# A change to a kernel

A Trainium2 kernel in Tile. Each change is traced through the code before it is run; then its result is given, and at the end why.

## The inputs

From the reference program:

~~~python
D_MODEL = 1024
BATCH = 1
SEQ = 256
DEPTH = 1
SSM_EXPAND = 2
D_INNER = SSM_EXPAND * D_MODEL
SSM_HEAD_DIM = 64
SSM_HEADS = D_INNER // SSM_HEAD_DIM
SSM_GROUPS = 4
D_STATE = 128
CONV_WIDTH = 4
SSD_CHUNK = 128
CONV_DIM = D_INNER + 2 * SSM_GROUPS * D_STATE
ATTN_HEADS = 16
KV_HEADS = 4
HEAD_DIM = 64
WINDOW = 128
N_EXPERTS = 32
TOP_K = 4
D_FF = D_MODEL
SWIGLU_LIMIT = 7.0
SWIGLU_ALPHA = 1.702
MOE_BLOCK = 256
N_BRANCHES = 2
LN_EPS = 1e-5
RMS_EPS = 1e-5
DEEPNORM_ALPHA = (2 * DEPTH) ** 0.25
DEEPNORM_BETA = (8 * DEPTH) ** -0.25
IN_SPLITS = (D_INNER, CONV_DIM, SSM_HEADS, ATTN_HEADS * HEAD_DIM, KV_HEADS * HEAD_DIM, KV_HEADS * HEAD_DIM, N_BRANCHES * D_MODEL)
IN_DIM = sum(IN_SPLITS)
V_SPLIT_INDEX = 5
kernel_name = 'hybrid_ssd_swa_moe_deepnorm'
~~~

The reference program's inputs, by name, type and shape:

~~~text
x: float32 [1, 256, 1024]
w_in: float32 [1, 1024, 8736]
conv_w: float32 [1, 4, 3072]
conv_b: float32 [1, 3072]
dt_bias: float32 [1, 32]
a_log: float32 [1, 32]
d_skip: float32 [1, 32]
ssm_norm_w: float32 [1, 2048]
w_ssm_out: float32 [1, 2048, 1024]
attn_sinks: float32 [1, 16]
w_attn_out: float32 [1, 1024, 1024]
b_gates: float32 [1, 2048]
w_mix_out: float32 [1, 1024, 1024]
ln1_g: float32 [1, 1024]
ln1_b: float32 [1, 1024]
w_router: float32 [1, 1024, 32]
b_router: float32 [1, 32]
w_gate_up: float32 [1, 32, 1024, 2048]
b_gate_up: float32 [1, 32, 2048]
w_down: float32 [1, 32, 1024, 1024]
b_down: float32 [1, 32, 1024]
ln2_g: float32 [1, 1024]
ln2_b: float32 [1, 1024]
~~~

## The kernel

This version passes the check below.

~~~python
import math
from contextlib import ExitStack
import concourse.bass as bass
import concourse.tile as tile
from concourse import mybir
from concourse._compat import with_exitstack
F = mybir.dt.float32
R = mybir.dt.float32r
I32 = mybir.dt.int32
AF = mybir.ActivationFunctionType
OP = mybir.AluOpType
AX = mybir.AxisListType
P = 128
D = 1024
NT = 256
KD = D // P
DI = 2048
NH = 32
NG = 4
NE = 32
CAP = 64
ALPHA = 2.0 ** 0.25
OFF_Z, OFF_XBC, OFF_DT, OFF_Q, OFF_K, OFF_V, OFF_G = 0, 2048, 5120, 5152, 6176, 6432, 6688
NEG = -1.0e30
NPAIR = 10
AH = 9
EXP_LN = "natural_log_exp_and_others"
EXP_TANH = "exp_and_others"
SILU = "silu_and_others"
OVER, AL = 27, 7
BIAS = 12 * 18 + 4
DT, DD, DE = 2, 4, 2
D3 = 4
L1 = 2
LG, LS = 1, 1
R1, R2 = 2.0, 2.0
SIDE = {"bank": 4, "xe": 1, "w4": 4}
TB = {"w1": 4, "w2": 3, "w4": 4}
@with_exitstack
def hybrid_layer(ctx, tc, x, w_in, conv_w, conv_b, dt_bias, a_log, d_skip, norm_w, w_ssm_out,
                 sinks, w_attn_out, b_gates, w_mix, ln1_g, ln1_b, w_router, b_router,
                 w_gate_up, b_gate_up, w_down, b_down, ln2_g, ln2_b, out, cap=CAP):
    nc = tc.nc
    ctx.enter_context(tc.manual_schedule())
    const = ctx.enter_context(tc.tile_pool(name="const", bufs=1))
    gran = ctx.enter_context(tc.tile_pool(name="gran", bufs=NPAIR))
    dram = ctx.enter_context(tc.tile_pool(name="dram", bufs=1, space=bass.MemoryType.DRAM))
    lone = ctx.enter_context(tc.tile_pool(name="lone", bufs=1))
    psum = ctx.enter_context(tc.tile_pool(name="psum", bufs=8, space=bass.MemoryType.PSUM))
    def ptile(name, dt=F):
        return gran.tile([P, 4096], dt, name=name, tag="g")
    def pair(name, dt=F):
        t = ptile(name, dt)
        return t[:, 0:2048], t[:, 2048:4096]
    def bank(name):
        return psum.tile([P, 512], F, name=name, tag="bank")
    def act(o, i, func=AF.Copy, **kw):
        return nc.scalar.activation(o, i, func, **kw)
    def tt(o, a, b, op):
        return nc.vector.tensor_tensor(o, a, b, op=op)
    def ts(o, a, s1, s2, op0, op1=None):
        if op1 is None:
            return nc.vector.tensor_scalar(o, a, s1, None, op0=op0)
        return nc.vector.tensor_scalar(o, a, s1, s2, op0=op0, op1=op1)
    def stt(o, a, s, b, op0, op1, **kw):
        return nc.vector.scalar_tensor_tensor(o, a, s, b, op0=op0, op1=op1, **kw)
    def mm(o, l, r, start, stop):
        return nc.tensor.matmul(o, l, r, start=start, stop=stop)
    def rows(ap, n, off=0):
        return bass.AP(tensor=ap.tensor, offset=ap.offset + off, ap=[[0, P], [1, n]])
    def sub_lo(lo, src, hi):
        tt(lo, src, hi.bitcast(F), OP.subtract)
    stream = []
    def add(ap, b):
        stream.append((ap, b))
    def w_cols(w, k0, nk, c0, nb):
        return w[0, k0 * P:(k0 + nk) * P, c0:c0 + nb].rearrange("(k p) n -> p k n", p=P)
    st = {"dma": 0, "split": 0, "la": 1}
    raws, splits = {}, {}
    single = lone.tile([P, 2048], F, name="single")
    ring = pair("ring")
    early, used, turn_ = {}, [-1, -1], [0]
    def load_raw(i, t):
        ap, nb = stream[i]
        t3 = t.rearrange("p (k n) -> p k n", n=nb)
        nk = 2048 // nb // len(halves(i))
        for k in range(len(halves(i))):
            nc.sync.dma_start(t3[:, k * nk:k * nk + nk], ap[:, k * nk:k * nk + nk])
        raws[i] = t
    def prefetch_raw():
        while st["dma"] < S_E:
            i = st["dma"]
            if i not in early:
                if used[turn_[0]] >= st["split"]:
                    break
                load_raw(i, ring[turn_[0]])
                used[turn_[0]] = i
                turn_[0] ^= 1
            st["dma"] += 1
    def load_early(*idx):
        for i, t in zip(idx, pair("ring")):
            early[i] = t
            load_raw(i, t)
    moe = [0]
    def prefetch(upto):
        while moe[0] < min(upto, len(stream) - S_E):
            m = moe[0]
            ap, nb = stream[S_E + m]
            t = ptile(f"w{m}").rearrange("p (k n) -> p k n", n=nb)
            last = S_E + m == len(stream) - 1
            for ks in (slice(0, 2), slice(2, 3), slice(3, 4)) if last else (slice(0, 4096 // nb),):
                nc.sync.dma_start(t[:, ks], ap[:, ks])
            raws[S_E + m] = t
            moe[0] += 1
    def halves(i):
        return [slice(0, 1024), slice(1024, 2048)] if i == 0 else [slice(0, 2048)]
    clock, due = [0], {}
    def later(d, fn):
        due.setdefault(clock[0] + d, []).append(fn)
    def run_due():
        for t in sorted(t for t in due if t <= clock[0]):
            for fn in due.pop(t):
                fn()
    def weights(i):
        prefetch_raw()
        split_ahead(i)
        prefetch_raw()
        nb = stream[i][1]
        return tuple(t.rearrange("p (k n) -> p k n", n=nb) for t in splits.pop(i))
    def expert_weights(n):
        m = n // 2
        prefetch(m + 1 + st["ahead"])
        t = raws[S_E + m]
        nk = t.shape[1] // 2
        return t[:, nk * (n % 2):nk * (n % 2) + nk].rearrange("p k (h n) -> p (k h) n", n=1024)
    def split_ahead(i):
        new = []
        while st["split"] <= min(i + st["la"], S_E - 1) and st["split"] in raws:
            j = st["split"]
            raw = raws.pop(j)
            hi, lo = pair(f"w{j}", R)
            for hs in halves(j):
                act(hi[:, hs], raw[:, hs])
                new.append((lo[:, hs], raw[:, hs], hi[:, hs]))
            splits[j] = (hi, lo)
            st["split"] += 1
        run_due()
        for lo, raw, hi in new:
            sub_lo(lo, raw, hi)
    def add_in(off, n):
        for j in range(n):
            add(w_cols(w_in, 0, 8, off + 256 * j, 256), 256)
    ORDER = ([("k", 0), ("v", 0)] + [("c", j) for j in (8, 9, 10, 11)]
             + [x_ for j in range(4) for x_ in (("q", j), ("c", 2 * j), ("c", 2 * j + 1))]
             + [("z", j) for j in range(4)] + [("g", j) for j in range(8)])
    for kind, j in ORDER:
        if kind == "z":
            for kh in range(2):
                add(w_cols(w_in, 4 * kh, 4, OFF_Z + 512 * j, 512), 512)
        else:
            off = {"c": OFF_XBC, "q": OFF_Q, "k": OFF_K, "v": OFF_V, "g": OFF_G}[kind]
            add(w_cols(w_in, 0, 8, off + 256 * j, 256), 256)
    S_AO = len(stream)
    for j in range(4):
        add(w_cols(w_attn_out, 0, 8, 256 * j, 256), 256)
    S_SO = len(stream)
    for j in range(4):
        for kh in range(2):
            add(w_cols(w_ssm_out, 8 * kh, 8, 256 * j, 256), 256)
    S_MIX = len(stream)
    for hf in range(2):
        for kh in range(2):
            add(w_cols(w_mix, 4 * kh, 4, 512 * hf, 512), 512)
    S_E = len(stream)
    slots = []
    for e in range(NE + 1):
        for kp in range(4 if e < NE else 0):
            slots.extend(("u", e, 2 * kp + j) for j in range(2))
            add(w_gate_up[0, e, 256 * kp:256 * (kp + 1)].rearrange("(p j) n -> p j n", j=2), 2048)
        for kp in range(2 if e else 0):
            slots.extend(("d", e - 1, 2 * kp + j) for j in range(2))
            add(w_down[0, e - 1, 512 * kp:512 * (kp + 1)].rearrange("(p j) n -> p j n", j=4), 1024)
    front = ExitStack()
    work = front.enter_context(tc.tile_pool(name="work", bufs=2))
    def w1(shape, name, dt=F):
        return work.tile(shape, dt, name=name, tag="w1", bufs=TB["w1"])
    def w2(shape, name):
        return work.tile(shape, F, name=name, tag="w2", bufs=TB["w2"])
    def w4(shape, name):
        return work.tile(shape, F, name=name, tag="w4", bufs=TB["w4"])
    def sm(name, n=64, dt=F):
        return work.tile([P, n], dt, name=name, bufs=1)
    def s64(name, shape=(P, 64), dt=F):
        return work.tile(list(shape), dt, name=name, tag="s64", bufs=6)
    xn3 = single.rearrange("p (c d) -> p c d", d=D)
    for c in range(2):
        nc.sync.dma_start(xn3[:, c], x[0, c * P:(c + 1) * P])
    for _ in range(2):
        prefetch_raw()
    wdt = w1([P, KD, 32], "wdt")
    nc.sync.dma_start(wdt, w_in[0, :, OFF_DT:OFF_DT + 32].rearrange("(k p) n -> p k n", p=P))
    cnat = w1([P, P], "cnat")
    nc.sync.dma_start(cnat[0:96], conv_w[0].rearrange("t (b p) -> (t b) p", p=P))
    nc.sync.dma_start(cnat[96:120], conv_b[0].rearrange("(b p) -> b p", p=P))
    dtb = work.tile([32, 1], F, name="dtb", bufs=1)
    nc.sync.dma_start(dtb, dt_bias[0].rearrange("(p o) -> p o", o=1))
    alog = sm("alog", 32)
    nc.sync.dma_start(alog, rows(a_log, 32))
    dsk = sm("dsk", 32)
    nc.sync.dma_start(dsk, rows(d_skip, 32))
    snk = sm("snk", 16)
    nc.sync.dma_start(snk, rows(sinks, 16))
    gnat = w2([16, P], "gnat")
    nc.sync.dma_start(gnat, b_gates[0].rearrange("(b p) -> b p", p=P))
    nc.scalar.preload_act_table_set(EXP_TANH)
    jp = w1([P, P], "jp")
    nc.gpsimd.iota(jp, pattern=[[1, P]], base=0, channel_multiplier=-1,
                   allow_small_or_imprecise_dtypes=True)
    ident = const.tile([P, P], F, name="ident")
    ts(ident, jp, 0.0, None, OP.is_equal)
    tle = sm("tle", P)
    ts(tle, jp, 0.0, None, OP.is_ge)
    tgt = sm("tgt", P)
    ts(tgt, jp, 0.0, None, OP.is_lt)
    slt = const.tile([P, P], F, name="slt")
    ts(slt, jp, 0.0, None, OP.is_gt)
    msk = sm("msk", 2 * P)
    ts(msk[:, 0:P], slt, NEG, None, OP.mult)
    ts(msk[:, P:2 * P], slt, 1.0, -NEG, OP.subtract, OP.mult)
    io64 = const.tile([P, 2, 64], F, name="io64")
    nc.gpsimd.iota(io64, pattern=[[0, 2], [1, 64]], base=0, channel_multiplier=0,
                   allow_small_or_imprecise_dtypes=True)
    if cap < 64:
        nc.vector.memset(io64[:, :, cap:], -5.0)
    xh, xl = (t.rearrange("p (k t) -> p k t", t=NT) for t in pair("x", R))
    xb = [bank(f"xt{kk}").rearrange("p (k c t) -> p k c t", k=2, c=2) for kk in range(4)]
    for kk in range(4):
        for k2 in range(2):
            nc.tensor.transpose(xb[kk][:, k2, 0], xn3[:, 0, (2 * kk + k2) * P:(2 * kk + k2 + 1) * P], ident)
    for kk in range(4):
        for k2 in range(2):
            nc.tensor.transpose(xb[kk][:, k2, 1], xn3[:, 1, (2 * kk + k2) * P:(2 * kk + k2 + 1) * P], ident)
        v = xb[kk].rearrange("p k c t -> p k (c t)")
        act(xh[:, 2 * kk:2 * kk + 2], v)
        sub_lo(xl[:, 2 * kk:2 * kk + 2], v, xh[:, 2 * kk:2 * kk + 2])
    tasks = []
    owed, pend = [0.0], [False]
    left = dict(SIDE)
    def need(d, when=None, **n):
        return clock[0] + d, when, n
    def done(**n):
        for k, v in n.items():
            left[k] += v
    def start(d, *gens):
        later(d, lambda: tasks.extend((t, next(t)) for t in gens))
    def advance():
        for i, (t, (at_, when, n)) in enumerate(tasks):
            if at_ > clock[0] or any(left[k] < v for k, v in n.items()) or (when and not when()):
                continue
            del tasks[i]
            for k, v in n.items():
                left[k] -= v
            try:
                tasks.insert(i, (t, next(t)))
            except StopIteration:
                pass
            return True
        return False
    def tick(end):
        clock[0] += 1
        if end:
            pend[0] = True
        else:
            run_due()
            side()
    def side():
        owed[0] = min(owed[0] + st.get("rate", 0), 4)
        while owed[0] >= 1 and advance():
            owed[0] -= 1
    def mm3(o, hi, lo, s, ah, al, first=True, last=True):
        for k in range(8):
            mm(o, hi[:, k, s], ah[:, k], first and k == 0, False)
            mm(o, hi[:, k, s], al[:, k], False, False)
        for k in range(8):
            mm(o, lo[:, k, s], ah[:, k], False, last and k == 7)
    nxt = [0]
    def take():
        nxt[0] += 1
        w = weights(nxt[0] - 1)
        if pend[0]:
            pend[0] = False
            side()
        return w
    def wstat(evac, delay=1):
        hi, lo = take()
        for b in range(2):
            o = bank("ws")[:, 0:NT]
            mm3(o, hi, lo, slice(b * P, (b + 1) * P), xh, xl)
            if delay:
                later(delay, lambda b=b, o=o: evac(b, o))
            else:
                evac(b, o)
            tick(b == 1)
    dtv, av, nega = sm("dtv"), sm("av"), sm("nega", 32)
    dtv3 = dtv.rearrange("p (c h) -> p c h", c=2)
    ccol = sm("ccol", 144)
    gcol = ccol[:, 128:144]
    dtT = w1([32, NT], "dtT")
    wdth, wdtl = w1([P, KD, 32], "wdth", R), w1([P, KD, 32], "wdtl", R)
    def dt_parts():
        act(wdth, wdt)
        sub_lo(wdtl, wdt, wdth)
    def dt_product():
        pdt = bank("pdt")
        for k in range(8):
            mm(pdt[0:32, 0:NT], wdth[:, k], xh[:, k], k == 0, False)
            mm(pdt[0:32, 0:NT], wdth[:, k], xl[:, k], False, False)
            mm(pdt[0:32, 0:NT], wdtl[:, k], xh[:, k], False, k == 7)
        pc = bank("pc")
        nc.tensor.transpose(pc[:, 0:120], cnat[0:120], ident[0:120, 0:120])
        nc.tensor.transpose(pc[:, 128:144], gnat, ident[0:16, 0:16])
        act(ccol[:, 0:120], pc[:, 0:120], scale=0.5)
        act(gcol, pc[:, 128:144], scale=0.5)
        ts(dtT, pdt[0:32, 0:NT], dtb[:, 0:1], None, OP.add)
    def dt_chain():
        pdn = bank("pdn")
        for c in range(2):
            nc.tensor.transpose(pdn[:, 32 * c:32 * c + 32], dtT[:, c * P:(c + 1) * P], ident[0:32, 0:32])
        dtr = s64("dtr")
        act(dtr, pdn[:, 0:64])
        u = s64("sp_u")
        act(u, dtr, AF.Abs)
        act(u, u, AF.Exp, scale=-1.0)
        act(nega, alog, AF.Exp)
        den = s64("sp_d")
        ts(den, u, 2.0, None, OP.add)
        nc.vector.reciprocal(den, den)
        s_ = s64("sp_s")
        tt(s_, u, den, OP.mult)
        s2 = s64("sp_s2")
        tt(s2, s_, s_, OP.mult)
        q_ = s64("sp_q")
        ts(q_, s2, 1.0 / 17.0, None, OP.mult)
        for n in (15, 13, 11, 9, 7, 5, 3):
            stt(q_, q_, 1.0 / n, s2, OP.add, OP.mult)
        stt(q_, q_, 1.0, s_, OP.add, OP.mult)
        ts(dtv, dtr, 0.0, None, OP.max)
        stt(dtv, q_, 2.0, dtv, OP.mult, OP.add)
        stt(av.rearrange("p (c h) -> p c h", c=2), dtv3, -1.0,
            nega[:, None, :].to_broadcast([P, 2, 32]), OP.mult, OP.mult)
    sz = pair("sz")
    BC = sz[1].rearrange("p (s g t) -> p s g t", s=2, g=4)
    qT, cb_t = pair("qcb")
    qT = qT.rearrange("p (b t) -> p b t", t=NT)
    xs = pair("xs")
    xd = pair("xd")
    def conv_block(blk, ps, dst):
        a = w1([P, NT], "cacc")
        w = [ccol[:, 24 * t + blk:24 * t + blk + 1] for t in range(4)]
        act(a, ps, AF.Identity, scale=w[3], bias=ccol[:, 96 + blk:97 + blk])
        def taps():
            for t in (2, 1, 0):
                n = NT - (3 - t)
                stt(a[:, 3 - t:], ps[:, 0:n], w[t], a[:, 3 - t:], OP.mult, OP.add)
        later(1, taps)
        later(2, lambda: act(dst, a, AF.Tanh))
        later(3, lambda: stt(dst, dst, 1.0, a, OP.add, OP.mult))
    def x_natural(j, xc):
        for c in range(2):
            pb = bank(f"xb{j}_{c}")
            for b in range(2):
                nc.tensor.transpose(pb[:, b * P:(b + 1) * P], xc[:, b, c * P:(c + 1) * P], ident)
            pv4 = pb[:, 0:256].rearrange("p (h d) -> p h d", d=64)
            hs = slice(4 * j, 4 * j + 4)
            cs = slice(256 * j, 256 * j + 256)
            tt(xs[c][:, cs].rearrange("p (h d) -> p h d", d=64), pv4,
               dtv3[:, c, hs].unsqueeze(2).to_broadcast([P, 4, 64]), OP.mult)
            tt(xd[c][:, cs].rearrange("p (h d) -> p h d", d=64), pv4,
               dsk[:, hs].unsqueeze(2).to_broadcast([P, 4, 64]), OP.mult)
    def conv(j):
        xc = w2([P, 2, NT], "xc") if j < 8 else None
        def ev(b, ps):
            if j >= 8:
                s, g = divmod(2 * j + b - 16, 4)
                conv_block(2 * j + b, ps, BC[:, s, g])
            else:
                conv_block(2 * j + b, ps, xc[:, b])
                if b:
                    later(5, lambda: x_natural(j, xc))
        wstat(ev, 0)
    cb_t = cb_t.rearrange("p (s g t) -> p s g t", s=4, g=4)
    Bn, cbm, c1 = cb_t[:, 0], [cb_t[:, 1], cb_t[:, 2]], cb_t[:, 3]
    eac, dte = sm("eac", 32), sm("dte", 32)
    ready = set()
    def prep():
        for c in range(2):
            yield need(1, bank=1)
            cs = slice(c * P, (c + 1) * P)
            pb = bank(f"cb{c}").rearrange("p (g t) -> p g t", g=4)
            for g in range(4):
                mm(pb[:, g], BC[:, 0, g, cs], BC[:, 1, g, cs], True, True)
            tt(cbm[c], pb, tle[:, None, :].to_broadcast([P, 4, P]), OP.mult)
            done(bank=1)
        yield need(1, bank=1)
        pb = bank("bnat").rearrange("p (g t) -> p g t", g=4)
        for g in range(4):
            nc.tensor.transpose(pb[:, g], BC[:, 0, g, 0:P], ident)
        act(Bn, pb)
        act(c1, BC[:, 1, :, P:2 * P])
        done(bank=1)
    acn = sm("acn")
    accd = dram.tile([64, P], F, name="accd")
    def decays():
        pa = bank("pacum")
        for c in range(2):
            mm(pa[:, 32 * c:32 * c + 32], tle, av[:, 32 * c:32 * c + 32], True, True)
        mm(pa[:, 64:96], tgt, av[:, 0:32], True, True)
        act(acn, pa[:, 0:64])
        act(eac, pa[:, 32:64], AF.Exp)
        act(dte, pa[:, 64:96], AF.Exp)
    def decay_rows():
        pr = bank("acT")
        nc.tensor.transpose(pr[0:64, 0:P], acn, ident)
        acT = w1([64, P], "acT")
        act(acT, pr[0:64, 0:P])
        nc.scalar.dma_start(accd, acT)
    def ssd(c, g):
        gcs = slice(512 * g, 512 * g + 512)
        yield need(0, w4=1, xe=1 - c)
        E = w4([P, 8, P], "E")
        r = 32 * c + 8 * g
        nc.gpsimd.dma_start(E, accd[r:r + 8].unsqueeze(0).to_broadcast([P, 8, P]))
        if c == 0:
            xe = w2([P, 512], "xe")
            nc.gpsimd.tensor_tensor(xe.rearrange("p (h d) -> p h d", d=64),
                                    xs[0][:, gcs].rearrange("p (h d) -> p h d", d=64),
                                    dte[:, 8 * g:8 * g + 8].unsqueeze(2).to_broadcast([P, 8, 64]), op=OP.mult)
        yield need(DE)
        for h in range(8):
            ts(E[:, h], E[:, h], acn[:, r + h:r + h + 1], 0.0, OP.subtract, OP.min)
        later(1, lambda: act(E, E, AF.Exp))
        later(2, lambda: tt(E, E, cbm[c][:, g, None, :].to_broadcast([P, 8, P]), OP.mult))
        yield need(1, (lambda: g in ready) if c else None, bank=1)
        if c == 0:
            pst = bank(f"st{g}")
            mm(pst, Bn[:, g], xe, True, True)
        else:
            po = bank(f"yo{g}")
            mm(po, c1[:, g], xs[0][:, gcs], True, True)
            def ev():
                tt(po.rearrange("p (h d) -> p h d", d=64), po.rearrange("p (h d) -> p h d", d=64),
                   eac[:, 8 * g:8 * g + 8].unsqueeze(2).to_broadcast([P, 8, 64]), OP.mult)
                tt(xd[1][:, gcs], po, xd[1][:, gcs], OP.add)
                done(bank=1)
            later(1, ev)
        yield need(2, bank=1)
        py = bank(f"yd{c}{g}")
        for h in range(8):
            mm(py[:, 64 * h:64 * h + 64], E[:, h], xs[c][:, 512 * g + 64 * h:512 * g + 64 * h + 64], True, True)
        def add_y():
            tt(xd[c][:, gcs], py, xd[c][:, gcs], OP.add)
            done(bank=1, w4=1)
            print("ALLOC", "ssd", c, g, nxt[0]); ready.add((c, g))
            if c == 0:
                act(xs[0][:, gcs], pst)
                later(1, lambda: ready.add(g))
                done(bank=1, xe=1)
        later(1, add_y)
    kv_t = single
    kT = kv_t[:, 0:1024].rearrange("p (s b t) -> p s b t", s=2, b=2)
    vn = kv_t[:, 1024:1536].rearrange("p (c n) -> p c n", c=2)
    att = {}
    def attention(kv, b):
        ns = 1 + b
        nk = ns * P
        srcs = [1, 0] if b else [0]
        yield need(0, bank=2, w4=1)
        sc = w4([P, 4, 256], "sc")
        pbs = [bank(f"s{kv}{b}{par}").rearrange("p (h n) -> p h n", h=2) for par in range(2)]
        for pr in range(2):
            for i, src in enumerate(srcs):
                for par in range(2):
                    rs = slice(64 * par, 64 * par + 64)
                    mm(pbs[par][:, pr, i * P:(i + 1) * P], qT[rs, 2 * kv + pr, b * P:(b + 1) * P],
                       kT[rs, (kv + par) % 2, kv // 2, src * P:(src + 1) * P], True, True)
        mx, es, sums = [work.tile([P, 4], F, name=n, bufs=4) for n in ("mx", "es", "sums")]
        def masked():
            for par in range(2):
                stt(sc[:, 2 * par:2 * par + 2, 0:nk], pbs[par][:, :, 0:nk], 0.125,
                    msk[:, None, 0:nk].to_broadcast([P, 2, nk]), OP.mult, OP.add)
            sv = snk[:, 4 * kv:4 * kv + 4].rearrange("p (a b) -> p b a", b=2)
            nc.vector.tensor_reduce(mx, sc[:, :, 0:nk], op=OP.max, axis=AX.X)
            mx2 = mx.rearrange("p (b a) -> p b a", b=2)
            tt(mx2, mx2, sv, OP.max)
            tt(es.rearrange("p (b a) -> p b a", b=2), sv, mx2, OP.subtract)
            ts(mx, mx, -1.0, None, OP.mult)
            done(bank=2)
        later(1, masked)
        yield need(2)
        for h in range(4):
            act(sc[:, h, 0:nk], sc[:, h, 0:nk], AF.Exp, bias=mx[:, h:h + 1], accum_out=sums[:, h:h + 1])
        act(es, es, AF.Exp)
        def scaled():
            tt(sums, sums, es, OP.add)
            nc.vector.reciprocal(sums, sums)
            nc.gpsimd.tensor_tensor(sc[:, :, 0:nk], sc[:, :, 0:nk],
                                    sums.unsqueeze(2).to_broadcast([P, 4, nk]), op=OP.mult)
        later(1, scaled)
        yield need(D3, bank=ns)
        pts = []
        for i in range(ns):
            pb = bank(f"pt{kv}{b}{i}").rearrange("p (h t) -> p h t", h=4)
            for h in range(4):
                nc.tensor.transpose(pb[:, h], sc[:, h, i * P:(i + 1) * P], ident)
            def ev(i=i, pb=pb):
                pt = sc.rearrange("p h n -> p (h n)")[:, 512 * i:512 * i + 512].rearrange("p (h t) -> p h t", h=4)
                act(pt, pb)
                pts.append(pt)
                done(bank=1)
            later(1, ev)
        yield need(2, bank=1)
        if "h" not in att:
            att["h"], att["l"] = (t.rearrange("p (b t) -> p b t", t=NT) for t in pair("att", R))
        po = bank(f"ao{kv}{b}")[:, 0:256].rearrange("p (r t) -> p r t", r=2)
        for i, src in enumerate(srcs):
            for par in range(2):
                mm(po[64 * par:64 * par + 64], vn[:, src, 64 * kv:64 * kv + 64], pts[i][:, 2 * par:2 * par + 2],
                   i == 0, i == ns - 1)
        oh = att["h"][:, 2 * kv:2 * kv + 2, b * P:(b + 1) * P]
        ol = att["l"][:, 2 * kv:2 * kv + 2, b * P:(b + 1) * P]
        def parts_():
            print("ALLOC", "attn", kv, b, nxt[0])
            act(oh, po)
            sub_lo(ol, po, oh)
            done(bank=1, w4=1)
        later(1, parts_)
    def rstd(dst, var, n, scale, eps, tag):
        v, y, t = [work.tile([P, n], F, name=x_ + tag, tag=x_, bufs=2) for x_ in ("rs_v", "rs_y", "rs_t")]
        ts(v, var, scale, eps, OP.mult, OP.add)
        act(y, v, AF.Ln)
        act(y, y, AF.Exp, scale=-0.5)
        def newton():
            tt(t, y, y, OP.mult)
            tt(t, t, v, OP.mult)
            ts(t, t, -0.5, 1.5, OP.mult, OP.add)
            tt(dst, y, t, OP.mult)
        return newton
    ss, rst = sm("ss", 8), sm("rst", 8)
    yT = {}
    def gated():
        for g in range(4):
            for c in range(2):
                yield need(0, lambda: (c, g) in ready and ("z", g) in ready)
                v, w, k = xd[c][:, 512 * g:512 * g + 512], sz[c][:, 512 * g:512 * g + 512], 4 * c + g
                stt(v, v, 0.5, w, OP.mult, OP.mult)
                later(1, lambda v=v, w=w, k=k: act(w, v, AF.Square, accum_out=ss[:, k:k + 1]))
        yield need(1)
        nwb = sz[0]
        nc.scalar.dma_start(nwb, rows(norm_w, DI))
        nc.scalar.preload_act_table_set(EXP_LN)
        rstd(rst, ss, 8, 1.0 / 512, 1e-5, "z")()
        nc.scalar.preload_act_table_set(EXP_TANH)
        yield need(1)
        for g in range(4):
            gcs = slice(512 * g, 512 * g + 512)
            if g % 2 == 0:
                print("ALLOC yt", nxt[0]); yT[g // 2] = [t.rearrange("p (b t) -> p b t", t=NT) for t in pair(f"yt{g}", R)]
            for c in range(2):
                stt(xd[c][:, gcs], xd[c][:, gcs], rst[:, 4 * c + g:4 * c + g + 1], nwb[:, gcs], OP.mult, OP.mult)
            for c in range(2):
                yield need(1, bank=1)
                pb = bank(f"yt{g}{c}").rearrange("p (b t) -> p b t", b=4)
                for b in range(4):
                    nc.tensor.transpose(pb[:, b], xd[c][:, 512 * g + b * P:512 * g + (b + 1) * P], ident)
                bs, cs = slice(4 * (g % 2), 4 * (g % 2) + 4), slice(c * P, (c + 1) * P)
                yh, yl = (t[:, bs, cs] for t in yT[g // 2])
                def ev(yh=yh, yl=yl, pb=pb):
                    act(yh, pb)
                    sub_lo(yl, pb, yh)
                    done(bank=1)
                later(1, ev)
        print("ALLOC", "gatedend", nxt[0]); load_early(S_MIX, S_MIX+1)
        prefetch(1)
    def mix_loads():
        xr = single.rearrange("p (c d) -> p c d", d=D)
        nc.sync.dma_start(xr, x[0].rearrange("(c p) d -> p c d", p=P))
        lnc = [w4([P, D], n) for n in ("lng", "lnb")]
        nc.sync.dma_start(lnc[0], rows(ln1_g, D))
        nc.sync.dma_start(lnc[1], rows(ln1_b, D))
        wr3 = w1([P, 8, 32], "wr")
        nc.sync.dma_start(wr3, w_router[0].rearrange("(k p) e -> p k e", p=P))
        br = w1([P, 32], "br")
        nc.sync.dma_start(br, rows(b_router, 32))
        return xr, lnc, wr3, br
    mixin = []
    st["la"], st["rate"] = L1, R1
    gts = []
    def part_dt():
        dt_product()
        later(1, dt_chain)
        later(DD, decays)
        later(DD + 1, decay_rows)
    for kind, j in ORDER:
        if kind == "c":
            conv(j)
            if j == 11:
                start(3, prep())
            elif j < 8 and j % 2:
                start(5, ssd(0, j // 2), ssd(1, j // 2))
        elif kind == "q":
            wstat(lambda b, ps, j=j: act(qT[:, 2 * j + b], ps))
            start(2, attention(j, 0), attention(j, 1))
        elif kind == "k":
            def ev(b, ps):
                act(kT[:, 0, b], ps)
                nc.vector.tensor_copy(kT[0:64, 1, b], ps[64:128])
                nc.vector.tensor_copy(kT[64:128, 1, b], ps[0:64])
            later(1, dt_parts)
            wstat(ev)
            later(DT, part_dt)
        elif kind == "g":
            if j == 0:
                st["la"] = LG
                gts.extend(t.rearrange("p (b t) -> p b t", t=NT) for t in pair("gate"))
            if j == 2:
                mixin.extend(mix_loads())
            def ev(b, ps, j=j):
                act(gts[j // 4][:, 2 * (j % 4) + b], ps, AF.Tanh, scale=0.5,
                    bias=gcol[:, 2 * j + b:2 * j + b + 1])
            wstat(ev)
        elif kind == "v":
            hi, lo = take()
            pv = bank("pv").rearrange("p (c n) -> p c n", c=2)
            for c in range(2):
                cs = slice(c * P, (c + 1) * P)
                for k in range(8):
                    mm(pv[:, c], xh[:, k, cs], hi[:, k], k == 0, False)
                    mm(pv[:, c], xl[:, k, cs], hi[:, k], False, False)
                    mm(pv[:, c], xh[:, k, cs], lo[:, k], False, k == 7)
                if c:
                    later(1, lambda: act(vn, pv))
                tick(c == 1)
        else:
            if j == 0:
                st["rate"] = R2
                start(0, gated())
            pz = [bank(f"z{j}_{c}") for c in range(2)]
            for kh in range(2):
                hi, lo = take()
                for c in range(2):
                    cs = slice(c * P, (c + 1) * P)
                    for k in range(4):
                        kk = 4 * kh + k
                        mm(pz[c], xh[:, kk, cs], hi[:, k], kk == 0, False)
                        mm(pz[c], xh[:, kk, cs], lo[:, k], False, False)
                        mm(pz[c], xl[:, kk, cs], hi[:, k], False, kk == 7)
                    if kh:
                        def ev(c=c, j=j, pz=pz):
                            v = sz[c][:, 512 * j:512 * j + 512]
                            act(v, pz[c], AF.Tanh, scale=0.5)
                            stt(v, v, 1.0, pz[c], OP.add, OP.mult)
                        later(1, ev)
                    tick(c == 1)
            later(2, lambda j=j: ready.add(("z", j)))
    bgn = [w4([32, D], f"bgn{i}") for i in range(2)]
    for i in range(2):
        nc.sync.dma_start(bgn[i], b_gate_up[0, :, D * i:D * i + D])
    mrg = gts[1]
    for n in range(4):
        hi, lo = take()
        for b in range(2):
            ps = bank(f"ya{n}{b}")[:, 0:NT]
            mm3(ps, hi, lo, slice(b * P, (b + 1) * P), att["h"], att["l"])
            later(1, lambda ps=ps, blk=2 * n + b: stt(mrg[:, blk], gts[1][:, blk], 1.0, ps, OP.add, OP.mult))
            tick(b == 1)
    bgu = const.tile([P, 16, 32], F, name="bgu")
    def bias_cols():
        pg = bank("pgu")
        for b in range(16):
            o = 512 * (b // 4 % 2) + b % 4
            nc.tensor.transpose(pg[:, 32 * b:32 * b + 32], bgn[b // 8][:, o:o + 509:4], ident[0:32, 0:32])
        pg3 = pg.rearrange("p (b e) -> p b e", e=32)
        act(bgu[:, 0:8], pg3[:, 0:8])
        ts(bgu[:, 8:16], pg3[:, 8:16], 1.0, None, OP.add)
    mh, ml = (t.rearrange("p (b t) -> p b t", t=NT) for t in pair("m", R))
    def merge(blk, ps):
        t = w1([P, NT], "mg")
        stt(t, gts[0][:, blk], 1.0, ps, OP.add, OP.mult)
        tt(mrg[:, blk], mrg[:, blk], t, OP.add)
        act(mh[:, blk], mrg[:, blk], scale=0.5)
        stt(ml[:, blk], mrg[:, blk], 0.5, mh[:, blk].bitcast(F), OP.mult, OP.subtract)
    st["la"] = LS
    for n in range(4):
        if n == 1:
            prefetch(2)
            nc.scalar.preload_act_table_set(EXP_LN)
        ps = [bank(f"yss{n}{b}")[:, 0:NT] for b in range(2)]
        for kh in range(2):
            hi, lo = take()
            if n == 3 and kh == 1:
                st["la"] = 2
            for b in range(2):
                mm3(ps[b], hi, lo, slice(b * P, (b + 1) * P), *yT[kh], kh == 0, kh == 1)
                if kh:
                    later(1, lambda b=b, n=n, ps=ps: merge(2 * n + b, ps[b]))
                tick(b == 1)
            if n == 0 and kh == 0:
                bias_cols()
    wm = []
    pm = [[bank(f"mix{c}{hf}") for hf in range(2)] for c in range(2)]
    def mix(c, q):
        hf, kh = divmod(q, 2)
        while len(wm) <= q:
            wm.append(take())
        hi, lo = wm[q]
        cs = slice(c * P, (c + 1) * P)
        for k in range(4):
            kk = 4 * kh + k
            mm(pm[c][hf], mh[:, kk, cs], hi[:, k], kk == 0, False)
            mm(pm[c][hf], mh[:, kk, cs], lo[:, k], False, False)
            mm(pm[c][hf], ml[:, kk, cs], hi[:, k], False, kk == 7)
    xr, lnc, wr3, br = mixin
    bst = work.tile([P, 2, 2, 6], F, name="bst", bufs=1)
    def resid(c, hf):
        hs = slice(512 * hf, 512 * hf + 512)
        stt(xr[:, c, hs], xr[:, c, hs], ALPHA, pm[c][hf], OP.mult, OP.add)
        nc.vector.bn_stats(bst[:, c, hf], xr[:, c, hs])
    hn = xr
    hT = [None, None]
    po = [[None, None], [None, None]]
    gw = const.tile([P, 2, 32], F, name="gw")
    posm = const.tile([P, 2, 32], F, name="posm")
    ia = const.tile([P, P], F, name="ia")
    ones = const.tile([P, P], F, name="ones")
    lg, mk = (const.tile([P, 2, 32], F, name=n) for n in ("lg", "mk"))
    nm, sw = (const.tile([P, 2], F, name=n) for n in ("nm", "sw"))
    rp, ex = s64("rp").rearrange("p (c e) -> p c e", c=2), gw
    t8 = s64("t8")[:, 0:16].rearrange("p (c e) -> p c e", c=2)
    ts(ia, ident, ALPHA, None, OP.mult)
    nc.vector.memset(ones, 1.0)
    def norm_scale(bs, tag):
        mv = work.tile([P, 2], F, name="mv" + tag, tag="mv", bufs=2)
        nc.vector.bn_aggr(mv, bs)
        r = work.tile([P, 1], F, name="rr" + tag, tag="rr", bufs=2)
        newton = rstd(r, mv[:, 1:2], 1, 1.0, 1e-5, tag)
        return lambda: newton() or (mv[:, 0:1], r)
    def norm_half(dst, src, mean, r, gb, hs):
        stt(dst, src, mean, gb[0][:, hs], OP.subtract, OP.mult)
        stt(dst, dst, r, gb[1][:, hs], OP.mult, OP.add)
    def norm(dst, src, bs, gb, tag):
        mean, r = norm_scale(bs, tag)()
        for hf in range(2):
            hs = slice(512 * hf, 512 * hf + 512)
            norm_half(dst[:, hs], src[hf], mean, r, gb, hs)
    def turn(c):
        hT[c] = w4([P, 8, P], f"hT{c}")
        for k4 in range(2):
            pb = bank(f"ht{c}{k4}").rearrange("p (k t) -> p k t", k=4)
            for k in range(4):
                nc.tensor.transpose(pb[:, k], hn[:, c, (4 * k4 + k) * P:(4 * k4 + k + 1) * P], ident)
            act(hT[c][:, 4 * k4:4 * k4 + 4], pb)
    pl = [None, None]
    def logits(c):
        pl[c] = bank(f"lg{c}")[:, 0:32]
        for k in range(8):
            mm(pl[c], hT[c][:, k], wr3[:, k], k == 0, k == 7)
    def top(c):
        tt(lg[:, c], pl[c], br, OP.add)
        nc.vector.max(t8[:, c], lg[:, c])
        ts(nm[:, c:c + 1], t8[:, c, 0:1], -1.0, None, OP.mult)
        nc.vector.memset(t8[:, c, 4:8], 3.0e38)
        nc.vector.match_replace(rp[:, c], t8[:, c], lg[:, c], -3.0e38)
        ts(mk[:, c], rp[:, c], -2.9e38, None, OP.is_le)
    pp = bank("pos").rearrange("p (c e) -> p c e", e=32)
    G2 = const.tile([P, 2, 2, 64], F, name="G2")
    def place(c):
        mm(pp[:, c], slt, mk[:, c], c == 0, True)
        stt(posm[:, c], pp[:, c], 1.0, mk[:, c], OP.add, OP.mult)
        ts(posm[:, c], posm[:, c], -1.0, None, OP.add)
    def one_hot(j, c):
        tt(G2[:, c], io64, posm[:, c, 2 * j:2 * j + 2].unsqueeze(2).to_broadcast([P, 2, 64]), OP.is_equal)
    def soft(c):
        act(ex[:, c], lg[:, c], AF.Exp, bias=nm[:, c:c + 1])
        stt(ex[:, c], ex[:, c], 1.0, mk[:, c], OP.mult, OP.mult, accum_out=sw[:, c:c + 1])
        nc.vector.reciprocal(sw[:, c:c + 1], sw[:, c:c + 1])
        ts(gw[:, c], ex[:, c], sw[:, c:c + 1], None, OP.mult)
    def residual(c):
        for hf in range(2):
            po[c][hf] = bank(f"out{c}{hf}")
            hs = slice(512 * hf, 512 * hf + 512)
            mm(po[c][hf], ia, hn[:, c, hs], True, False)
    def first_norm(c):
        norm(hn[:, c], [xr[:, c, 0:512], xr[:, c, 512:1024]], bst[:, c].rearrange("p a b -> p (a b)"), lnc, f"l1{c}")
    run_due()
    st["la"] = 4
    split_ahead(S_MIX)
    prefetch(4)
    mix(0, 0)
    mix(0, 1)
    resid(0, 0)
    prefetch(5)
    mix(1, 0)
    prefetch(6)
    mix(1, 1)
    resid(1, 0)
    prefetch(7)
    mix(0, 2)
    mix(0, 3)
    resid(0, 1)
    mix(1, 2)
    first_norm(0)
    mix(1, 3)
    resid(1, 1)
    prefetch(10)
    turn(0)
    first_norm(1)
    logits(0)
    residual(0)
    top(0)
    turn(1)
    place(0)
    one_hot(0, 0)
    logits(1)
    mm(pp[:, 1], ones, mk[:, 0], True, False)
    residual(1)
    top(1)
    place(1)
    one_hot(0, 1)
    nxt_moe = nxt[0]
    assert nxt_moe == S_E
    cnt = const.tile([1, 1], F, name="cnt")
    cnti = const.tile([1, 1], I32, name="cnti")
    gwT, bd = [], []
    def count_rows():
        mm(pp[:, 2], ones, mk[:, 0], True, False)
        mm(pp[:, 2], ones, mk[:, 1], False, True)
        nc.vector.tensor_reduce(cnt, pp[0:1, 2], op=OP.max, axis=AX.X)
        nc.vector.tensor_copy(cnti, cnt)
    def load_bd():
        bd.append(mo.tile([32, D], F, name="bd", bufs=1))
        nc.gpsimd.dma_start(bd[0], b_down[0])
    def gates_turned(n):
        pgt = bank("gwT")
        for c in range(2):
            nc.tensor.transpose(pgt[0:32, c * P:(c + 1) * P], gw[:, c], ident)
        gwT.append(mo.tile([P, NT], F, name="S", bufs=2))
        at(n + 1, lambda: act(gwT[0][0:32], pgt[0:32, 0:NT]))
    def bias_down():
        for c in range(2):
            for hf in range(2):
                mm(po[c][hf], gwT[0][0:32, c * P:(c + 1) * P], bd[0][:, 512 * hf:512 * hf + 512], False, False)
    front.close()
    mo = ctx.enter_context(tc.tile_pool(name="mo", bufs=2))
    more = ctx.enter_context(tc.tile_pool(name="more", bufs=2))
    st["ahead"] = AH
    XG, acts, hgs = {}, {}, {}
    events = {}
    def at(n, fn, pre=True):
        events.setdefault((n, pre), []).append(fn)
    def fire(n, pre):
        for fn in events.pop((n, pre), []):
            fn()
    def gather(n, j):
        if n is not None:
            one_hot(j, 0)
            one_hot(j, 1)
        XG[j] = more.tile([P, 2, 8, 64], F, name=f"xg{j}", tag="xg")
        def unit(kq, n):
            pb = bank(f"xg{j}{kq}").rearrange("p (q n) -> p q n", q=4)
            for k in range(4):
                o = 256 * (2 * kq + k // 2) + k % 2
                for c in range(2):
                    mm(pb[:, k], hn[:, c, o:o + 255:2], G2[:, c], c == 0, c == 1)
            ev = lambda: act(XG[j][:, :, 4 * kq:4 * kq + 4].rearrange("p e q s -> p q e s"),
                             pb.rearrange("p q (e s) -> p q e s", e=2))
            ev() if n is None else at(n + 1, ev)
        for kq, o in enumerate((1, 4)):
            if n is None:
                unit(kq, None)
            else:
                at(n + o, lambda kq=kq, o=o: unit(kq, n + o), pre=False)
    def done_u(n, e, banks):
        gu, T = [], []
        def evac():
            for hf in range(2):
                t = mo.tile([P, 512], F, name="gu", bufs=2)
                if hf:
                    nc.vector.tensor_copy(t, banks[hf])
                else:
                    act(t, banks[hf])
                gu.append(t)
        def turned():
            g = mo.tile([P, 8, 64], F, name="hg", bufs=1)
            t = mo.tile([P, 8, 64], F, name="hl", bufs=1)
            for hf in range(2):
                pb = bank(f"tu{e}{hf}").rearrange("p (b s) -> p b s", b=4)
                for b in range(4):
                    nc.tensor.transpose(pb[:, b], gu[hf][:, b:b + 509:4], ident)
                bs = slice(4 * hf, 4 * hf + 4)
                tt(g[:, bs], pb[:, :, 0:64], bgu[:, 4 * hf:4 * hf + 4, e:e + 1].to_broadcast([P, 4, 64]), OP.add)
                tt(t[:, bs], pb[:, :, 64:128],
                   bgu[:, 8 + 4 * hf:12 + 4 * hf, e:e + 1].to_broadcast([P, 4, 64]), OP.add)
            ts(g, g, 7.0, None, OP.min)
            ts(t, t, 8.0, -6.0, OP.min, OP.max)
            T.extend((g, t))
        def gated_unit():
            g, t = T
            act(g, g, AF.Silu, scale=1.702)
            a = mo.tile([P, 8, 64], F, name="ac", bufs=2)
            stt(a, g, 1.0 / 1.702, t, OP.mult, OP.mult)
            acts[e] = a
            if e == NE - 1:
                nc.scalar.preload_act_table_set(EXP_LN)
        if e == OVER:
            evac()
            turned()
            gated_unit()
            overflow()
        else:
            at(n + 1, evac)
            at(n + 1, turned, pre=False)
            at(n + 2, gated_unit, pre=False)
    def scale_rows(n, e):
        gg = [mo.tile([P, 2, 64], F, name="gg", bufs=2) for c in range(2)]
        S = mo.tile([P, NT], F, name="S", bufs=2)
        for c in range(2):
            ts(gg[c], io64, posm[:, c, e:e + 1], gw[:, c, e:e + 1], OP.is_equal, OP.mult)
        def f():
            pb = bank(f"S{e}")[:, 0:NT]
            for c in range(2):
                nc.tensor.transpose(pb[:, c * P:(c + 1) * P], gg[c], ident)
            at(n + 2, lambda: act(S, pb))
        at(n + 1, f, pre=False)
        return S
    def done_d(n, e, b_, S):
        y = mo.tile([P, 512], F, name="y", bufs=2)
        last = e == NE - 1
        def f():
            for c in range(2):
                for hf in range(2):
                    rs = slice(64 * hf, 64 * hf + 64)
                    mm(po[c][hf], S[rs, c * P:(c + 1) * P], y[rs], False, last)
        if last:
            act(y, b_)
            f()
        else:
            at(n + 1, lambda: act(y, b_))
            at(n + 1, f, pre=False)
    def overflow():
        ns = (NT - cap) // 2
        def half(t, *shape):
            n = math.prod(shape)
            dims = " ".join("abc"[:len(shape)])
            return t[:, 0:n].rearrange(f"p ({dims}) -> p {dims}", **dict(zip("abc", shape)))
        tx, tg = pair("oxsg")
        tr, te = pair("oraw")
        xg, sg, raw, ev = half(tx, 2, 8, ns), half(tg, 2, 8, ns), half(tr, 2, 1024), half(te, 2, 1024)
        aa = xg
        bk = [bank(f"obk{i}") for i in range(4)]
        ios = half(tx[:, 16 * ns:], 2, ns)
        gs = half(tg[:, 16 * ns:], 2, 2, ns)
        Ss = half(mo.tile([P, 512], F, name="y", bufs=2), 2, NT)
        nc.gpsimd.iota(ios, pattern=[[ns, 2], [1, ns]], base=cap, channel_multiplier=0,
                       allow_small_or_imprecise_dtypes=True)
        def big(w, c0, lhs, e):
            for kp in range(4):
                if w is w_down:
                    rows_ = w[0, e, 512 * (kp // 2):512 * (kp // 2) + 512].rearrange("(p j) n -> p j n", j=4)
                    rows_ = rows_[:, 2 * (kp % 2):2 * (kp % 2) + 2]
                else:
                    rows_ = w[0, e, 256 * kp:256 * (kp + 1), c0:c0 + 1024].rearrange("(k p) n -> p k n", p=P)
                nc.gpsimd.dma_start(raw, rows_)
                for k in range(2):
                    for s in range(2):
                        for hf in range(2):
                            mm(bk[2 * s + hf][0:ns], lhs[:, s, 2 * kp + k], raw[:, k, 512 * hf:512 * hf + 512],
                               kp == 0 and k == 0, kp == 3 and k == 1)
            for s in range(2):
                for hf in range(2):
                    act(ev[0:ns, s, 512 * hf:512 * hf + 512], bk[2 * s + hf][0:ns])
        def flip(o, e, bias):
            for s in range(2):
                for b4 in range(2):
                    pb = bk[2 * s + b4][:, 0:4 * ns].rearrange("p (k n) -> p k n", n=ns)
                    for b in range(4):
                        f = 512 * b4 + b
                        nc.tensor.transpose(pb[:, b], ev[0:ns, s, f:f + 509:4], ident[0:ns, 0:ns])
                    tt(o[:, s, 4 * b4:4 * b4 + 4], pb,
                       bgu[:, bias + 4 * b4:bias + 4 * b4 + 4, e:e + 1].to_broadcast([P, 4, ns]), OP.add)
        def one_expert(e):
            for s in range(2):
                for c in range(2):
                    ts(gs[:, 0, c], ios[:, s], posm[:, c, e:e + 1], None, OP.is_equal)
                    ts(gs[:, 1, c], gs[:, 0, c], gw[:, c, e:e + 1], None, OP.mult)
                for k4 in range(2):
                    pb = bk[k4][:, 0:4 * ns].rearrange("p (k n) -> p k n", n=ns)
                    for k in range(4):
                        kk = slice((4 * k4 + k) * P, (4 * k4 + k + 1) * P)
                        for c in range(2):
                            mm(pb[:, k], hn[:, c, kk], gs[:, 0, c], c == 0, c == 1)
                    act(xg[:, s, 4 * k4:4 * k4 + 4], pb)
                for c in range(2):
                    nc.tensor.transpose(bk[2][0:ns, c * P:(c + 1) * P], gs[:, 1, c], ident)
                act(Ss[0:ns, s], bk[2][0:ns, 0:NT])
            big(w_gate_up, 0, xg, e)
            flip(sg, e, 0)
            ts(sg, sg, 7.0, None, OP.min)
            act(sg, sg, AF.Silu, scale=1.702)
            big(w_gate_up, 1024, xg, e)
            flip(aa, e, 8)
            ts(aa, aa, 8.0, -6.0, OP.min, OP.max)
            ts(sg, sg, 1.0 / 1.702, None, OP.mult)
            tt(aa, aa, sg, OP.mult)
            big(w_down, 0, aa, e)
            for s in range(2):
                for c in range(2):
                    for hf in range(2):
                        mm(po[c][hf], Ss[0:ns, s, c * P:(c + 1) * P], ev[0:ns, s, 512 * hf:512 * hf + 512],
                           False, False)
        cv = nc.values_load(cnti[0:1, 0:1], min_val=0, max_val=NT,
                            engines=[mybir.EngineType.Activation, mybir.EngineType.PE,
                                     mybir.EngineType.DVE, mybir.EngineType.Pool])
        with tc.If(cv > cap):
            for e in range(NE):
                one_expert(e)
    gather(None, 0)
    at(0, lambda: (soft(0), soft(1), nc.scalar.preload_act_table_set(SILU)), pre=False)
    at(4, count_rows, pre=False)
    at(BIAS - 40, load_bd, pre=False)
    at(BIAS, lambda: gates_turned(BIAS), pre=False)
    at(BIAS + 2, bias_down, pre=False)
    cur = None
    for n, (kind, e, kp) in enumerate(slots):
        fire(n, True)
        if kp == 0:
            cur = [bank(f"{kind}{e}{hf}") for hf in range(2 if kind == "u" else 1)]
            if kind == "u" and e % 2 and e + 1 < NE:
                gather(n, e // 2 + 1)
            if kind == "d":
                S = scale_rows(n, e)
            if kind == "u" and e == OVER - 2:
                st["ahead"] = AL
        w = expert_weights(n)
        if kind == "u":
            for hf in range(2):
                for h_ in range(2):
                    mm(cur[hf][64 * h_:64 * h_ + 64], XG[e // 2][:, e % 2, kp], w[:, h_, 512 * hf:512 * hf + 512],
                       kp == 0, kp == 7)
        else:
            for j in range(2):
                for hf in range(2):
                    mm(cur[0][64 * hf:64 * hf + 64], acts[e][:, 2 * kp + j], w[:, j, 512 * hf:512 * hf + 512],
                       kp == 0 and j == 0, kp == 3 and j == 1)
        fire(n, False)
        if kind == "u" and kp == 7:
            done_u(n, e, cur)
        elif kind == "d" and kp == 3:
            done_d(n, e, cur[0], S)
    lnd, res = (t.rearrange("p (s d) -> p s d", d=D) for t in pair("lnd"))
    lnd = [lnd[:, 0], lnd[:, 1]]
    nc.sync.dma_start(lnd[0], rows(ln2_g, D))
    nc.sync.dma_start(lnd[1], rows(ln2_b, D))
    work = mo
    bs = mo.tile([P, 2, 2, 6], F, name="bs2", bufs=1)
    scale = []
    for c in range(2):
        for hf in range(2):
            nc.vector.bn_stats(bs[:, c, hf], po[c][hf])
        scale.append(norm_scale(bs[:, c].rearrange("p a b -> p (a b)"), f"l2{c}"))
    for c in range(2):
        scale[c] = scale[c]()
        for hf in range(2):
            hs = slice(512 * hf, 512 * hf + 512)
            norm_half(res[:, c, hs], po[c][hf], *scale[c], lnd, hs)
            nc.sync.dma_start(out[0, c * P:(c + 1) * P, hs], res[:, c, hs])
_INS = ['x', 'w_in', 'conv_w', 'conv_b', 'dt_bias', 'a_log', 'd_skip', 'ssm_norm_w', 'w_ssm_out', 'attn_sinks',
        'w_attn_out', 'b_gates', 'w_mix_out', 'ln1_g', 'ln1_b', 'w_router', 'b_router', 'w_gate_up', 'b_gate_up',
        'w_down', 'b_down', 'ln2_g', 'ln2_b']
_OUTS = [((1, 256, 1024), 'float32')]
def kernel(**inputs):
    import numpy as _np
    import concourse.bacc as _bacc
    import concourse.tile as _tile
    from concourse import mybir as _mybir
    from concourse.bass_utils import run_bass_kernel_spmd as _run
    nc = _bacc.Bacc("TRN2", target_bir_lowering=False, num_devices=1)
    arrays, args = {}, []
    for name in _INS:
        a = _np.ascontiguousarray(inputs[name])
        arrays[f"in_{name}_dram"] = a
        args.append(nc.dram_tensor(f"in_{name}_dram", a.shape, _mybir.dt.from_np(a.dtype), kind="ExternalInput").ap())
    for i, (shape, dtype) in enumerate(_OUTS):
        dt = _mybir.dt.from_np(_np.dtype(dtype))
        args.append(nc.dram_tensor(f"out_{i}_dram", shape, dt, kind="ExternalOutput").ap())
    with _tile.TileContext(nc) as tc:
        hybrid_layer(tc, *args)
    r = _run(nc, [arrays], core_ids=[0])
    got = tuple(r.results[0][f"out_{i}_dram"] for i in range(len(_OUTS)))
    return got[0]
~~~

## The check

Each version is built for the chip and then run in the instruction-level simulator with its race detector on. The run must end, and the outputs must be finite and agree with the reference within bounds. A version can fail by a data race, a semaphore race, a deadlock, NaN or inf, wrong values, a read of memory that it has not written, or a refusal by the build. The simulator fills memory that was never written with NaN and refuses most reads of bytes that still belong to an earlier tile. Tile gives a tile its slot at its first write; tiles of one tag take their slots in the order in which the code first writes them, while other ready work may be reordered; a deadlock over slots is found when the kernel is built. The race detector takes semaphore waits and drains, with what follows from them, as order. Queue order serves between TensorE's matmuls and transposes, except in the row-tile case below; on another engine it does not order a compute instruction's write after an earlier compute instruction's read, whatever the distance. It also counts as data races, when nothing orders them, two engines on one PSUM bank and 32-partition quadrant, reads included; two matmuls from different row tiles of one tiling mode into one bank and quadrant; and two Pool instructions in which different Q7 cores both read or both write the same 16 partitions, the cores being counted from each operand's start partition. A wait on an engine's compute instruction covers its earlier compute instructions. Most reads of SBUF or PSUM bytes last written under another tensor's name are refused, padding included.

## Change 1, to the kernel above

~~~diff
--- before.py
+++ after.py
@@ -437,9 +437,9 @@
                                     dte[:, 8 * g:8 * g + 8].unsqueeze(2).to_broadcast([P, 8, 64]), op=OP.mult)
         yield need(DE)
         for h in range(8):
-            ts(E[:, h], E[:, h], acn[:, r + h:r + h + 1], 0.0, OP.subtract, OP.min)
-        later(1, lambda: act(E, E, AF.Exp))
-        later(2, lambda: tt(E, E, cbm[c][:, g, None, :].to_broadcast([P, 8, P]), OP.mult))
+            act(E[:, h], E[:, h], AF.Relu, scale=-1.0, bias=acn[:, r + h:r + h + 1])
+        act(E, E, AF.Exp, scale=-1.0)
+        later(1, lambda: tt(E, E, cbm[c][:, g, None, :].to_broadcast([P, 8, P]), OP.mult))
         yield need(1, (lambda: g in ready) if c else None, bank=1)
         if c == 0:
             pst = bank(f"st{g}")
@@ -696,9 +696,11 @@
             nc.scalar.preload_act_table_set(EXP_LN)
         ps = [bank(f"yss{n}{b}")[:, 0:NT] for b in range(2)]
         for kh in range(2):
+            if n == 3 and kh == 1:
+                st["la"] = 2
             hi, lo = take()
             if n == 3 and kh == 1:
-                st["la"] = 2
+                prefetch(3)
             for b in range(2):
                 mm3(ps[b], hi, lo, slice(b * P, (b + 1) * P), *yT[kh], kh == 0, kh == 1)
                 if kh:
~~~

### Trace

1. The diff, hunk by hunk.
 - `ssd`: eight DVE `ts(... OP.subtract, OP.min)` per E tile become eight ACT `Relu` with `scale=-1.0, bias=acn[:, r+h]`. The `Exp` gets `scale=-1.0` and moves from `later(1)` into the stage itself. The `cbm` multiply moves from `later(2)` to `later(1)`. Touched: tag w4 (E), `acn`.
 - SSM output loop, n=3, kh=1: `st["la"] = 2` moves ahead of `take()`, and `prefetch(3)` follows it. Touched: tag "g" (10 slots), ring halves, the early pair, expert tile m=2.

2. Algebra. Before: exp(min(E-acn, 0)). After: Relu(acn-E) = max(acn-E, 0), then exp of its negative, which is exp(min(E-acn, 0)). The two agree; masked entries become exp(0)=1 and `cbm` zeroes them as before.

3. Operands. The bias is a [128,1] fp32 SBUF column and the scale an immediate; ACTIVATE computes func(scale*in+bias). Column r+h reaches at most 32+24+7=63 of 64. The Trainium skill says cheap functions such as relu sit in every table set, so Relu is present beside Exp.

4. Does the multiply still precede the product? Let the stage run at clock t. The multiply is due at t+1. Next comes `need(1, ...)`, then `need(2, bank=1)`, so `mm(py..., E[:, h], ...)` runs at t+3 or later. `run_due()` runs ahead of `side()` in `tick`, and inside `weights` ahead of the postponed `side()`. The multiply is therefore traced first. The in-place Relu, Exp and multiply are tracked tile accesses, and Tile emits their semaphores, same-engine ones included.

5. Could ACT, now waiting on E's DMA, block something that DMA needs? The DMA reads `accd`, written by `nc.scalar.dma_start(accd, acT)`, traced many ticks earlier. E's w4 slot is counted by `left["w4"]` and returned after the previous user's last access is traced. Behind E on Pool, `xe` needs a w2 slot. With c0's block starting at T, c0's xc lives T+2..T+6, c1's T+4..T+8, c2's from T+8, so two xc and one xe fit three slots. All waits point backwards in the program.

6. The new `la`. `take()` at n=3, kh=1 is weights(S_MIX-1). With la=2, `split_ahead` goes to min(S_MIX+1, S_E-1). Both raws exist through `load_early(S_MIX, S_MIX+1)`. The old code split only S_MIX here; its `la = 2` was followed by `la = 4` before any further split.

7. Do ten granules suffice? At `take(S_MIX-2)`: ring, early pair, expert 0, expert 1, gate, m, yt0, yt2, w(S_MIX-2), w(S_MIX-1) make 10. The n=3, kh=0 matmuls are then the last readers of yt0 and w(S_MIX-2), leaving 8. Splitting S_MIX and S_MIX+1 brings 10. For their slots, those ACT copies wait only on matmuls already traced, which need none of the new tiles.

8. `prefetch(3)` would be an eleventh. Are there readers of the early pair still to come? Its readers are the `act` and `sub_lo` of both splits, all traced inside that same `take()`. So it is released: 9 plus expert 2 makes 10. The DMA on the sync queue waits for these DVE subtractions, which depend on nothing later.

9. Are the raws S_MIX+2 and +3 behind that waiting DMA? `prefetch_raw` runs within `weights`; `used` holds S_MIX-2 and S_MIX-1, both below `split`, so both ring halves are loaded before `prefetch(3)`.

10. Afterwards. The explicit `run_due()` traces the last merge, finishing gate; yt2 and w(S_MIX-1) ended with the matmuls. Live: ring, experts 0-2, m, w(S_MIX), w(S_MIX+1) = 7. `split_ahead(S_MIX)` adds two: 9. The ring is then finished: 8. `prefetch(4)` adds expert 3: 9, and `prefetch(5)` makes 10, after which the sequence is unchanged. `moe[0]` prevents a second load of expert 2.

11. PSUM: no new bank is allocated; the n=2 merges that free the pair were traced by the end of the previous take. The split tiles are written in full by `hi` and `lo`, as `halves(j)` is the whole 2048 columns.

12. Weighing: the riskiest access is expert 2's first write with ten granules full. It is closed by `new.append((lo[:, hs], raw[:, hs], hi[:, hs]))` and the closing `sub_lo` loop, which finish the early pair first. No fault found; a pass is forecast.

Verdict before the run: it passes the check (chance of passing: 88 in 100).

### Result

The version passed the check.

## Why change 1 passed

A near version produced NaN or inf:

~~~text
NonfiniteError: dt.float32@E_1215_set+768:[[1024, 128], [1, 128]]_acted has 4 nonfinite elements, 0.0244140625%
~~~

From that version to this one:

~~~diff
--- before.py
+++ after.py
@@ -409,5 +409,5 @@
         act(c1, BC[:, 1, :, P:2 * P])
         done(bank=1)
-    acn, acneg = sm("acn"), sm("acneg")
+    acn = sm("acn")
     accd = dram.tile([64, P], F, name="accd")
     def decays():
@@ -417,5 +417,4 @@
         mm(pa[:, 64:96], tgt, av[:, 0:32], True, True)
         act(acn, pa[:, 0:64])
-        ts(acneg, acn, -1.0, None, OP.mult)
         act(eac, pa[:, 32:64], AF.Exp)
         act(dte, pa[:, 64:96], AF.Exp)
@@ -439,6 +438,7 @@
         yield need(DE)
         for h in range(8):
-            act(E[:, h], E[:, h], AF.Exp, bias=acneg[:, r + h:r + h + 1])
-        later(1, lambda: stt(E, E, 1.0, cbm[c][:, g, None, :].to_broadcast([P, 8, P]), OP.min, OP.mult))
+            act(E[:, h], E[:, h], AF.Relu, scale=-1.0, bias=acn[:, r + h:r + h + 1])
+        act(E, E, AF.Exp, scale=-1.0)
+        later(1, lambda: tt(E, E, cbm[c][:, g, None, :].to_broadcast([P, 8, P]), OP.mult))
         yield need(1, (lambda: g in ready) if c else None, bank=1)
         if c == 0:
~~~

The weakest place is the decay exponent. On the masked side of E, where `tle` later gives zero, `E - acn` is positive: `av` carries the factor -1.0, so the running sums fall. An exponential there can overflow fp32 before any mask is applied.

The near version did exactly that: `act(E[:, h], E[:, h], AF.Exp, bias=acneg[:, r + h:r + h + 1])` ran with no clamp, and `OP.min` with 1.0 came only in the following `stt`. The message names the output of an activation: pattern `[[1024, 128], [1, 128]]` at offset 768. That is one 128-column block of an 8 x 128 E tile; 768 / 128 = 6, so likely h = 6. Four of 128 x 128 = 16384 elements is the printed 0.0244140625%. The message does not print c, g or the values; the version that passed reads the same `E` and `acn`, so the arguments are finite and an `Exp` without a clamp can only have overflowed. The later minimum could not help, because the check looks at the activation's own result.

In this version `act(E[:, h], E[:, h], AF.Relu, scale=-1.0, bias=acn[:, r + h:r + h + 1])` gives max(acn - E, 0), and `act(E, E, AF.Exp, scale=-1.0)` sees only arguments of zero or less. Its result stays at about 1 or below, and `cbm` zeroes the masked part. The rule, finite values on the way as well as in the outputs, comes from the message; the bound comes from the code.

The trace in hindsight. Step 2 decided it: max(acn - E, 0), then the exponential of its negative, keeps the clamp ahead of `Exp`. It left unsaid that without this the intermediate can overflow, and step 12 named expert 2's slot as the riskiest access instead. Step 9 gives a false reason, though its conclusion holds; the other steps stand. Recounted: column 56 + 7 = 63 is the last; the product runs at t+3 or later against a multiply at t+1; granules go 10, 8, 10, 9, 10, then 7, 9, 8, 9, 10. Against step 9, `used` never holds S_MIX-2 and S_MIX-1 with both below `split`: the second `prefetch_raw()` of the take for S_MIX-3 replaces S_MIX-2 by S_MIX+2 (S_MIX and S_MIX+1 are skipped as early), and that of the take for S_MIX-2 replaces S_MIX-1 by S_MIX+3, so both raws are issued before `prefetch(3)`. The pass settles the slot and queue questions for this build; nothing was run on a chip.

To carry over. When a clamp around an exponential is moved or rewritten, check the largest argument that reaches `Exp` on masked elements too; a minimum or mask applied afterwards does not keep the intermediate finite.
